# A change to a kernel

A Trainium2 kernel in Tile. Each change is traced through the code before it is run; then its result is given, and at the end why.

## The inputs

From the reference program:

~~~python
D_MODEL = 1024
BATCH = 1
SEQ = 1024
DEPTH = 4
N_MIXERS = 3
EPS = 1e-6
N_GLA = (DEPTH + 2) // 3
N_SGU = (DEPTH + 1) // 3
N_FOX = DEPTH // 3
GLA_HEADS = 4
GLA_DK = D_MODEL // (2 * GLA_HEADS)
GLA_DV = D_MODEL // GLA_HEADS
GLA_KD = GLA_HEADS * GLA_DK
GLA_VD = GLA_HEADS * GLA_DV
GLA_RANK = 16
GLA_NORMALIZER = 16.0
GLA_CHUNK = 64
GLA_IN = 2 * GLA_KD + 2 * GLA_VD + GLA_RANK
SGU_WIDTH = D_MODEL
SGU_GROUPS = 4
SGU_GDIM = SGU_WIDTH // SGU_GROUPS
SGU_CHUNK = 128
SGU_IN = 3 * SGU_WIDTH
FOX_HEADS = 16
FOX_DH = 64
FOX_AD = FOX_HEADS * FOX_DH
FOX_BLOCK = 128
FOX_IN = 4 * FOX_AD + FOX_HEADS
FORGET_BIAS_INIT = 2.0
kernel_name = "hybrid_gla_sgu_fox_trunk"
_drawn_inputs = setup_inputs
def setup_inputs(seed: int = 0) -> dict:
    key = jax.random.key(seed)
    ks = jax.random.split(key, 32)
    D = D_MODEL
    nrm = lambda k, shape, s: jax.random.normal(k, shape, jnp.float32) * s
    return {
        "x": nrm(ks[0], (BATCH, SEQ, D), 1.0),
        "c": nrm(ks[1], (BATCH, D), 1.0),
        "norm_pre_g": 1.0 + nrm(ks[2], (DEPTH, D), 0.1),
        "norm_post_g": 1.0 + nrm(ks[3], (DEPTH, D), 0.1),
        "w_mod": nrm(ks[4], (DEPTH, D, 3 * D), D ** -0.5),
        "b_mod": nrm(ks[5], (DEPTH, 3 * D), 0.01),
        "gla_w_in": nrm(ks[6], (N_GLA, D, GLA_IN), D ** -0.5),
        "gla_w_a2": nrm(ks[7], (N_GLA, GLA_RANK, GLA_KD), GLA_RANK ** -0.5),
        "gla_b_a": nrm(ks[8], (N_GLA, GLA_KD), 0.1),
        "gla_g_head": 1.0 + nrm(ks[9], (N_GLA, GLA_HEADS, GLA_DV), 0.1),
        "gla_w_out": nrm(ks[10], (N_GLA, GLA_VD, D), GLA_VD ** -0.5),
        "sgu_w_in": nrm(ks[11], (N_SGU, D, SGU_IN), D ** -0.5),
        "sgu_ln_g": 1.0 + nrm(ks[12], (N_SGU, SGU_WIDTH), 0.1),
        "sgu_ln_b": nrm(ks[13], (N_SGU, SGU_WIDTH), 0.1),
        "sgu_w_s": nrm(ks[14], (N_SGU, SGU_GROUPS, SGU_CHUNK, SGU_CHUNK), SGU_CHUNK ** -0.5),
        "sgu_b_s": 1.0 + nrm(ks[15], (N_SGU, SGU_GROUPS, SGU_CHUNK), 0.1),
        "sgu_w_out": nrm(ks[16], (N_SGU, SGU_WIDTH, D), SGU_WIDTH ** -0.5),
        "fox_w_in": nrm(ks[17], (N_FOX, D, FOX_IN), D ** -0.5),
        "fox_b_f": FORGET_BIAS_INIT + nrm(ks[18], (N_FOX, FOX_HEADS), 0.1),
        "fox_g_q": 1.0 + nrm(ks[19], (N_FOX, FOX_DH), 0.1),
        "fox_g_k": 1.0 + nrm(ks[20], (N_FOX, FOX_DH), 0.1),
        "fox_w_out": nrm(ks[21], (N_FOX, FOX_AD, D), FOX_AD ** -0.5),
    }
def setup_inputs(seed=0):
    import zlib
    import numpy as np
    out = dict(_drawn_inputs(seed))
    spreads = {}
    factors = {'fox_b_f': 25.896, 'fox_g_q': 2.889, 'fox_g_k': 2.991}
    for name, (base, spread) in spreads.items():
        noise = np.random.default_rng([zlib.crc32(name.encode()), seed]).standard_normal(out[name].shape)
        drawn = base * np.exp(spread * noise) if base else spread * noise
        out[name] = __import__('jax').numpy.asarray(drawn.astype(out[name].dtype))
    for name, factor in factors.items():
        out[name] = (out[name] * factor).astype(out[name].dtype)
    return out
~~~

## The kernel

This version passes the check below.

~~~python
from contextlib import ExitStack
import concourse.bass as bass
import concourse.tile as tile
from concourse import mybir
from concourse.masks import make_identity
from concourse._compat import with_exitstack
F32 = mybir.dt.float32
F32R = mybir.dt.float32r
U32 = mybir.dt.uint32
AF = mybir.ActivationFunctionType
ALU = mybir.AluOpType
AX = mybir.AxisListType
P = 128
SEQ = 1024
D = 1024
NT = SEQ // P
KT = D // P
EPS = 1e-6
BIG = 1.0e30
GLA_H, GLA_DK, GLA_DV = 4, 128, 256
LEVELS = (64, 32, 16, 8, 4, 2, 1)
FOX_H, FOX_DH = 16, 64
class Trunk:
    def __init__(self, ctx, tc, a, out, layers):
        self.tc, self.nc, self.a, self.out, self.layers = tc, tc.nc, a, out, layers
        PS = bass.MemoryType.PSUM
        pool = lambda name, bufs, **kw: ctx.enter_context(tc.tile_pool(name=name, bufs=bufs, **kw))
        self.cp = pool("const", 1)
        self.hp = pool("hp", 1)
        self.wp = pool("wp", 8)
        self.sp = pool("sp", 32)
        self.tp = pool("tp", 2)
        self.mp = pool("mp", 4)
        self.pj = pool("pj", 3, space=PS)
        self.pm = pool("pm", 3, space=PS)
        self.pb = pool("pb", 2, space=PS)
        self.dp = pool("dp", 1, space=bass.MemoryType.DRAM)
        self.n = 0
        self.bg = []
        self.wseq, self.wdone, self.wnext = [], [], 0
    def nm(self, s):
        self.n += 1
        return f"{s}_{self.n}"
    def s2(self, shape, dt=F32):
        return self.sp.tile([P] + shape, dt, tag="s2", name=self.nm("s2"))
    def s2f(self, shape, dt=F32):
        return self.sp.tile([P] + shape, dt, tag="s2", name=self.nm("s2"))
    def small(self, shape, dt=F32, tag="sm", bufs=None):
        return self.mp.tile([P] + shape, dt, tag=tag, name=self.nm(tag), bufs=bufs)
    def ps(self, tag="pj"):
        p = {"pj": self.pj, "pm": self.pm, "pb": self.pb}[tag]
        return p.tile([P, 512], F32, tag=tag, name=self.nm(tag))
    def setup(self):
        nc, cp, a = self.nc, self.cp, self.a
        self.ident = cp.tile([P, P], F32, name="ident")
        make_identity(nc, self.ident)
        self.ones = cp.tile([P, P], F32, name="ones")
        nc.vector.memset(self.ones, 1.0)
        self.half = cp.tile([P, 8], F32, name="neghalf")
        nc.vector.memset(self.half, -0.5)
        self.junk = cp.tile([P, 256], mybir.dt.bfloat16, name="junk")
        L = a["norm_pre_g"].shape[0]
        rows = cp.tile([P, P], F32, name="rows")
        nc.vector.memset(rows, 0.0)
        n = 0
        self.vcol = {}
        def put(key, ap, cnt):
            nonlocal n
            nc.sync.dma_start(out=rows[n:n + cnt, 0:ap.shape[1]], in_=ap)
            self.vcol[key] = n
            n += cnt
        put("c", a["c"].rearrange("b (k p) -> (b k) p", p=P), KT)
        put("gpre", a["norm_pre_g"].rearrange("l (k p) -> (l k) p", p=P), L * KT)
        put("ghead", a["gla_g_head"].rearrange("l h (k p) -> (l h k) p", p=P), 2 * 8)
        put("ba", a["gla_b_a"].rearrange("l (k p) -> (l k) p", p=P), 2 * 4)
        self.vcol["gq"] = n
        nc.sync.dma_start(out=rows[n:n + 1, 0:64], in_=a["fox_g_q"])
        nc.sync.dma_start(out=rows[n:n + 1, 64:128], in_=a["fox_g_q"])
        self.vcol["gk"] = n + 1
        nc.sync.dma_start(out=rows[n + 1:n + 2, 0:64], in_=a["fox_g_k"])
        nc.sync.dma_start(out=rows[n + 1:n + 2, 64:128], in_=a["fox_g_k"])
        n += 2
        put("bf", a["fox_b_f"], 1)
        pt = self.ps("pm")
        nc.tensor.transpose(pt[:, 0:P], rows, self.ident)
        self.vec = cp.tile([P, P], F32, name="vec")
        nc.vector.tensor_copy(self.vec, pt[:, 0:P])
        c0 = self.vcol["c"]
        th = cp.tile([P, KT], F32, name="cth")
        nc.scalar.activation(th, self.vec[:, c0:c0 + KT], AF.Tanh, scale=0.5)
        nc.vector.scalar_tensor_tensor(th, th, 1.0, self.vec[:, c0:c0 + KT], op0=ALU.add, op1=ALU.mult)
        self.cond = cp.tile([P, KT], F32, name="cond")
        nc.vector.tensor_scalar(self.cond, th, 0.5, None, op0=ALU.mult)
        g0 = self.vcol["ghead"]
        self.ghalf = cp.tile([P, 16], F32, name="ghalf")
        nc.vector.tensor_scalar(self.ghalf, self.vec[:, g0:g0 + 16], 0.5, None, op0=ALU.mult)
        self.lmask = cp.tile([P, len(LEVELS), 64], U32, name="lmask")
        mf = self.s2([len(LEVELS), 64])
        nc.vector.memset(mf, 1.0)
        for li, s in enumerate(LEVELS):
            nb = 64 // s
            v = mf[:, li, :].rearrange("p (b s) -> p b s", s=s)
            nc.gpsimd.affine_select(out=v, in_=v, pattern=[[-2 * s, nb], [0, s]], compare_op=ALU.is_ge,
                                    fill=0.0, base=0, channel_multiplier=1)
            nc.gpsimd.affine_select(out=v, in_=v, pattern=[[2 * s, nb], [0, s]], compare_op=ALU.is_ge,
                                    fill=0.0, base=s - 1, channel_multiplier=-1)
        nc.vector.tensor_copy(self.lmask, mf)
        self.hTh = self.hp.tile([P, KT, SEQ], F32R, name="hTh")
        self.hTl = self.hp.tile([P, KT, SEQ], F32R, name="hTl")
        self.xd = [self.dp.tile([SEQ, D], F32, name=f"xd{i}") for i in range(max(1, len(self.layers) - 1))]
        self.yd = [self.dp.tile([SEQ, D], F32, name=f"yd{i}") for i in range(len(self.layers))]
        self.G = [None] * 4
        self.SH = [None] * 4
        self.gg = [None] * 4
    def mod_pieces(self, l, cols, eng, wide=False):
        nc, a = self.nc, self.a
        if cols[0] < 4:
            self.G[l] = self.cp.tile([P, KT], F32, name=f"G{l}")
            self.SH[l] = self.cp.tile([P, KT], F32, name=f"SH{l}")
        else:
            self.gg[l] = self.cp.tile([P, D], F32, tag="gg", name=f"gg{l}", bufs=1)
        G, SH, gg = self.G[l], self.SH[l], self.gg[l]
        pieces = []
        def col(j):
            st = {}
            def begin():
                acc = self.sp.tile([P, 512], F32, tag="md", name=self.nm("md"), bufs=3)
                nc.gpsimd.memset(acc, 0.0)
                nc.sync.dma_start(out=acc[0:1, :], in_=a["b_mod"][l:l + 1, j * 512:(j + 1) * 512])
                st["acc"] = acc
            def step(kp):
                w = [self.s2([512]) if wide else self.sp.tile([P, 512], F32, tag="md", name=self.nm("md"), bufs=3)
                     for _ in range(2)]
                for i in range(2):
                    kt = 2 * kp + i
                    nc.sync.dma_start(out=w[i], in_=a["w_mod"][l, kt * P:(kt + 1) * P, j * 512:(j + 1) * 512])
                    e = eng[j % len(eng)]
                    e.scalar_tensor_tensor(st["acc"], w[i], self.cond[:, kt:kt + 1], st["acc"],
                                           op0=ALU.mult, op1=ALU.add)
            def finish():
                acc = st["acc"]
                if j < 4:
                    pt = self.ps("pm")
                    for i in range(4):
                        nc.tensor.matmul(pt[:, i:i + 1], acc[:, i * P:(i + 1) * P], self.ones[:, 0:1],
                                         start=True, stop=True)
                    k0 = (j % 2) * 4
                    if j < 2:
                        nc.vector.tensor_copy(SH[:, k0:k0 + 4], pt[:, 0:4])
                    else:
                        g0 = self.vcol["gpre"] + l * KT + k0
                        nc.vector.scalar_tensor_tensor(G[:, k0:k0 + 4], pt[:, 0:4], 1.0, self.vec[:, g0:g0 + 4],
                                                       op0=ALU.add, op1=ALU.mult)
                else:
                    cs = (j - 4) * 512
                    gp = self.s2([512])
                    nc.sync.dma_start(out=gp, in_=a["norm_post_g"][l:l + 1, cs:cs + 512].partition_broadcast(P))
                    pt = self.ps("pm")
                    nc.tensor.matmul(pt, self.ones, acc, start=True, stop=True)
                    nc.vector.tensor_tensor(gg[:, cs:cs + 512], pt, gp, op=ALU.mult)
            pieces.append(lambda: (begin(), step(0)))
            for kp in range(1, 4):
                pieces.append((lambda kp: lambda: (step(kp), finish() if kp == 3 else None))(kp))
        for j in cols:
            col(j)
        return pieces
    def background(self, n):
        for _ in range(min(n, len(self.bg))):
            self.bg.pop(0)()
    def load_w(self, srcs):
        nc = self.nc
        ncol = sum(s.shape[1] for s in srcs)
        parts = []
        for p4 in range(2):
            raw = self.wp.tile([P, 4, ncol], F32, tag="wraw", name=self.nm("wraw"), bufs=2)
            c = 0
            for s in srcs:
                w = s.shape[1]
                nc.sync.dma_start(out=raw[:, :, c:c + w],
                                  in_=s[p4 * 512:(p4 + 1) * 512, :].rearrange("(k p) n -> p k n", p=P))
                c += w
            hi = self.wp.tile([P, 4, ncol], F32R, tag="whl", name=self.nm("whi"))
            lo = self.wp.tile([P, 4, ncol], F32R, tag="whl", name=self.nm("wlo"))
            nc.scalar.copy(hi, raw)
            nc.gpsimd.tensor_tensor(lo, raw, hi.bitcast(F32), op=ALU.subtract)
            parts.append((hi, lo))
        return lambda kt: (parts[kt // 4][0][:, kt % 4, :], parts[kt // 4][1][:, kt % 4, :])
    def plan(self, srcs):
        self.wseq.append(srcs)
    def getw(self):
        while len(self.wdone) < min(self.wnext + 2, len(self.wseq)):
            self.wdone.append(self.load_w(self.wseq[len(self.wdone)]))
        w = self.wdone[self.wnext]
        self.wnext += 1
        return w
    def mm3(self, ps, lh, ll, rh, rl, first, last):
        nc = self.nc
        nc.tensor.matmul(ps, lh, rh, start=first, stop=False)
        nc.tensor.matmul(ps, lh, rl, start=False, stop=False)
        nc.tensor.matmul(ps, ll, rh, start=False, stop=last)
    def proj_tok(self, w, t, ncol, c0=0):
        ps = self.ps("pj")
        ts = slice(t * P, (t + 1) * P)
        for kt in range(KT):
            wh, wl = w(kt)
            self.mm3(ps[:, 0:ncol], self.hTh[:, kt, ts], self.hTl[:, kt, ts],
                     wh[:, c0:c0 + ncol], wl[:, c0:c0 + ncol], kt == 0, kt == KT - 1)
        return ps
    def proj_feat(self, w, c0, hf):
        ps = self.ps("pj")
        ts = slice(hf * 512, (hf + 1) * 512)
        for kt in range(KT):
            wh, wl = w(kt)
            self.mm3(ps, wh[:, c0:c0 + P], wl[:, c0:c0 + P], self.hTh[:, kt, ts], self.hTl[:, kt, ts],
                     kt == 0, kt == KT - 1)
        return ps
    def rsq(self, ss, n, scale, bias=EPS):
        nc = self.nc
        r = self.small([n], tag=f"r{n}")
        nc.gpsimd.tensor_scalar(r, ss, scale, bias, op0=ALU.mult, op1=ALU.add)
        nc.gpsimd.tensor_tensor(r, r, self.half[:, 0:1].to_broadcast([P, n]) if n > 8 else self.half[:, 0:n], op=ALU.pow)
        return r
    def entry_a(self, t, xt):
        nc = self.nc
        ss = self.small([1], tag="ss1")
        xn = self.tp.tile([P, D], F32, tag="x", name=self.nm("xn"), bufs=3)
        nc.scalar.activation(xn, xt, AF.Square, accum_out=ss)
        r = self.rsq(ss, 1, 1.0 / D)
        nc.vector.tensor_scalar(xn, xt, r, None, op0=ALU.mult)
        pts = []
        for k4 in range(2):
            pt = self.ps("pm")
            for i in range(4):
                kt = k4 * 4 + i
                nc.tensor.transpose(pt[:, i * P:(i + 1) * P], xn[:, kt * P:(kt + 1) * P], self.ident)
            pts.append(pt)
        return pts
    def entry_b(self, l, t, k4, src, h32):
        nc = self.nc
        G, SH = self.G[l], self.SH[l]
        ks, ts = slice(k4 * 4, (k4 + 1) * 4), slice(t * P, (t + 1) * P)
        for i in range(4):
            kt = k4 * 4 + i
            if i < 2:
                nc.vector.tensor_scalar(h32[:, i, :], src[:, i * P:(i + 1) * P], G[:, kt:kt + 1], SH[:, kt:kt + 1],
                                        op0=ALU.mult, op1=ALU.add)
            else:
                nc.scalar.activation(h32[:, i, :], src[:, i * P:(i + 1) * P], AF.Identity, scale=G[:, kt:kt + 1],
                                     bias=SH[:, kt:kt + 1])
        hi = self.hTh[:, ks, ts]
        nc.scalar.copy(hi, h32)
        e = nc.vector if k4 else nc.gpsimd
        e.tensor_tensor(self.hTl[:, ks, ts], h32, hi.bitcast(F32), op=ALU.subtract)
    def entry(self, l, t, xt):
        for k4, pt in enumerate(self.entry_a(t, xt)):
            self.entry_b(l, t, k4, pt, self.s2([4, P]))
    def plan_out(self, w_out):
        for _ in range(2):
            for cb in range(4):
                self.plan([w_out[:, cb * 256:(cb + 1) * 256]])
    def out_proj(self, li, l, x_src):
        nc = self.nc
        nxt = self.layers[li + 1] if li + 1 < len(self.layers) else None
        for hf in range(2):
            o = [[self.s2([512]) for _ in range(2)] for _ in range(4)]
            ss = [self.small([4], tag="so4", bufs=8) for _ in range(4)]
            for cb in range(4):
                w = self.getw()
                for t in range(4):
                    ps = self.proj_tok(w, hf * 4 + t, 256)
                    nc.vector.tensor_tensor(o[t][cb // 2][:, (cb % 2) * 256:(cb % 2) * 256 + 256], ps[:, 0:256],
                                            self.gg[l][:, cb * 256:(cb + 1) * 256], op=ALU.mult)
                    nc.scalar.activation(self.junk, ps[:, 0:256], AF.Square, accum_out=ss[t][:, cb:cb + 1])
                self.background(1)
            for t in range(4):
                tt = hf * 4 + t
                xt = self.tp.tile([P, D], F32, tag="x", name=self.nm("x"), bufs=3)
                nc.sync.dma_start(out=xt, in_=x_src[tt * P:(tt + 1) * P, :])
                s1 = self.small([1], tag="ss1")
                nc.vector.reduce_sum(s1, ss[t], axis=AX.X)
                r = self.rsq(s1, 1, 1.0 / D)
                for c in range(2):
                    cs = slice(c * 512, (c + 1) * 512)
                    nc.vector.scalar_tensor_tensor(xt[:, cs], o[t][c], r, xt[:, cs], op0=ALU.mult, op1=ALU.add)
                dst = self.out if nxt is None else self.xd[li]
                nc.sync.dma_start(out=dst[tt * P:(tt + 1) * P, :], in_=xt)
                if nxt is not None:
                    self.entry(nxt, tt, xt)
    def split_feat(self, li, kept):
        nc = self.nc
        for hf in range(2):
            ts = slice(hf * 512, (hf + 1) * 512)
            for kt in range(KT):
                if kt in kept:
                    y = kept[kt][hf]
                else:
                    y = self.s2([512])
                    nc.sync.dma_start(out=y, in_=self.yd[li][kt * P:(kt + 1) * P, ts])
                nc.scalar.copy(self.hTh[:, kt, ts], y)
                e = nc.vector if kt % 2 else nc.gpsimd
                e.tensor_tensor(self.hTl[:, kt, ts], y, self.hTh[:, kt, ts].bitcast(F32), op=ALU.subtract)
    def split_tok(self, li, kept, yscale):
        nc = self.nc
        for t in range(NT):
            ts = slice(t * P, (t + 1) * P)
            ya, yb = self.s2([512]), self.s2([256])
            nc.sync.dma_start(out=ya, in_=self.yd[li][ts, 0:512])
            nc.sync.dma_start(out=yb, in_=self.yd[li][ts, 512:768])
            for k4 in range(2):
                pt = self.ps("pm")
                for i in range(4):
                    kt = k4 * 4 + i
                    if kt < 4:
                        src = ya[:, kt * P:(kt + 1) * P]
                    elif kt < 6:
                        src = yb[:, (kt - 4) * P:(kt - 3) * P]
                    else:
                        src = kept[t // 2][:, t % 2, (kt - 6) * P:(kt - 5) * P]
                    nc.tensor.transpose(pt[:, i * P:(i + 1) * P], src, self.ident)
                ks = slice(k4 * 4, k4 * 4 + 4)
                y32 = self.s2([4, P])
                nc.vector.tensor_tensor(y32, pt.rearrange("p (k t) -> p k t", t=P),
                                        yscale[:, ks].unsqueeze(2).to_broadcast([P, 4, P]), op=ALU.mult)
                nc.scalar.copy(self.hTh[:, ks, ts], y32)
                nc.gpsimd.tensor_tensor(self.hTl[:, ks, ts], y32, self.hTh[:, ks, ts].bitcast(F32), op=ALU.subtract)
    def gla(self, li, l, x_src):
        nc, a = self.nc, self.a
        j = l // 3
        w_in, w_out = a["gla_w_in"][j], a["gla_w_out"][j]
        QO, KO, VO, ZO, AO = 0, 512, 1024, 2048, 3072
        wa2 = self.s2([512])[0:16]
        nc.sync.dma_start(out=wa2, in_=a["gla_w_a2"][j])
        alT = [self.s2([512])[0:16] for _ in range(2)]
        q, k, v, b, o, r = {}, {}, {}, {}, {}, {}
        def plan_v(h):
            self.plan([w_in[:, VO + h * 256:VO + (h + 1) * 256]] + ([w_in[:, AO:AO + 16]] if h == 0 else []))
        def plan_qk(h):
            self.plan([w_in[:, QO + h * P:QO + (h + 1) * P], w_in[:, KO + h * P:KO + (h + 1) * P]])
        def plan_z(h):
            self.plan([w_in[:, ZO + h * 256:ZO + (h + 1) * 256]])
        def do_v(h, w, hf):
            ncol = 272 if h == 0 else 256
            if h == 0:
                al = self.small([4, 16], tag="al")
            for t in range(hf * 4, hf * 4 + 4):
                ps = self.proj_tok(w, t, ncol)
                if t % 2 == 0:
                    v[h, t // 2] = self.s2([2, 256])
                nc.scalar.copy(v[h, t // 2][:, t % 2, :], ps[:, 0:256])
                if h == 0:
                    nc.vector.tensor_copy(al[:, t % 4, :], ps[:, 256:272])
            if h == 0:
                pt = self.ps("pm")
                for t in range(4):
                    nc.tensor.transpose(pt[0:16, t * P:(t + 1) * P], al[:, t, :], self.ident)
                nc.vector.tensor_copy(alT[hf], pt[0:16, :])
        def do_qk(h, w, hf):
            ps = self.proj_feat(w, 0, hf)
            q[h, hf] = self.s2([512])
            nc.scalar.activation(q[h, hf], ps, AF.Copy, scale=GLA_DK ** -0.5)
            ps = self.proj_feat(w, P, hf)
            k[h, hf] = self.s2([512])
            nc.vector.tensor_copy(k[h, hf], ps)
        def decay(h, hf):
            ba = self.vec[:, self.vcol["ba"] + j * 4 + h:self.vcol["ba"] + j * 4 + h + 1]
            ps = self.ps("pm")
            nc.tensor.matmul(ps, wa2[:, h * P:(h + 1) * P], alT[hf], start=True, stop=True)
            t1 = self.s2([512])
            nc.scalar.activation(t1, ps, AF.Abs, bias=ba)
            mn = self.s2([512])
            nc.vector.tensor_scalar(mn, ps, ba, 0.0, op0=ALU.add, op1=ALU.min)
            nc.scalar.activation(t1, t1, AF.Exp, scale=-1.0)
            nc.scalar.activation(t1, t1, AF.Ln, bias=1.0)
            nc.vector.tensor_tensor(mn, mn, t1, op=ALU.subtract)
            b[h, hf] = self.s2([512])
            for c in range(4):
                cs = slice(c * P, (c + 1) * P)
                nc.vector.tensor_tensor_scan(b[h, hf][:, cs], self.ones, mn[:, cs], 0.0, op0=ALU.mult, op1=ALU.add)
        IS = 1.0 / 16.0
        state = {}
        def mix(h, hf):
            qh, kh, bh = q[h, hf], k[h, hf], b[h, hf]
            b3 = bh.rearrange("p (c t) -> p c t", t=P)
            qe = self.s2([512])
            nc.scalar.activation(qe, bh, AF.Exp, scale=IS)
            ebl = self.small([4], tag="ebl")
            nc.vector.tensor_copy(ebl, qe.rearrange("p (c t) -> p c t", t=P)[:, :, P - 1])
            nc.gpsimd.tensor_tensor(qe, qe, qh, op=ALU.mult)
            qk = self.s2([512])
            nc.gpsimd.tensor_tensor(qk, qh, kh, op=ALU.mult)
            pa = self.ps("pm")
            for c in range(4):
                nc.tensor.matmul(pa[:, c:c + 1], qk[:, c * P:(c + 1) * P], self.ones[:, 0:1], start=True, stop=True)
            a0 = self.small([4], tag="a0")
            nc.vector.tensor_copy(a0, pa[:, 0:4])
            ke = self.s2([512])
            k3 = ke.rearrange("p (c t) -> p c t", t=P)
            nc.vector.tensor_tensor(k3, b3[:, :, P - 1:P].to_broadcast([P, 4, P]), b3, op=ALU.subtract)
            nc.scalar.activation(ke, ke, AF.Exp, scale=IS)
            nc.gpsimd.tensor_tensor(ke, ke, kh, op=ALU.mult)
            pt = self.ps("pm")
            for c in range(4):
                nc.tensor.transpose(pt[:, c * P:(c + 1) * P], ke[:, c * P:(c + 1) * P], self.ident)
            keT = self.s2([4, P])
            nc.scalar.copy(keT.rearrange("p c d -> p (c d)"), pt)
            ets = []
            for s in LEVELS:
                et = self.s2([512])
                view = lambda ap: ap.rearrange("p (n s) -> p n s", s=2 * s)
                ev, bv, qv, kv = view(et), view(bh), view(qh), view(kh)
                nb = 512 // (2 * s)
                ref = bv[:, :, s - 1:s].to_broadcast([P, nb, s])
                nc.vector.tensor_tensor(ev[:, :, s:], bv[:, :, s:], ref, op=ALU.subtract)
                if s > 1:
                    nc.vector.tensor_tensor(ev[:, :, 0:s], ref, bv[:, :, 0:s], op=ALU.subtract)
                    nc.scalar.activation(et, et, AF.Exp, scale=IS)
                    nc.gpsimd.tensor_tensor(ev[:, :, 0:s], ev[:, :, 0:s], kv[:, :, 0:s], op=ALU.mult)
                else:
                    nc.scalar.activation(ev[:, :, 1:2], ev[:, :, 1:2], AF.Exp, scale=IS)
                nc.vector.tensor_tensor(ev[:, :, s:], ev[:, :, s:], qv[:, :, s:], op=ALU.mult)
                ets.append(et)
            for cp in range(2):
                at = self.tp.tile([P, 2, P], F32, tag="at", name=self.nm("at"), bufs=2)
                for i in range(2):
                    lp = self.ps("pb")
                    c0 = (cp * 2 + i) * P
                    for n, s in enumerate(LEVELS):
                        et = ets[n]
                        lhs = et if s > 1 else kh
                        nc.tensor.matmul(lp[:, n * 64:(n + 1) * 64], lhs[:, c0:c0 + P],
                                         et[:, c0:c0 + P].rearrange("p (n s) -> p n s", s=2 * s)[:, :, s:],
                                         start=True, stop=True)
                    nc.vector.tensor_scalar(at[:, i, :], self.ident, a0[:, cp * 2 + i:cp * 2 + i + 1], None, op0=ALU.mult)
                    for n, s in enumerate(LEVELS):
                        nc.vector.copy_predicated(
                            at[:, i, :].rearrange("p (n s) -> p n s", s=2 * s)[:, :, s:],
                            self.lmask[:, n, :].rearrange("p (n s) -> p n s", s=s),
                            lp[:, n * 64:(n + 1) * 64].rearrange("p (n s) -> p n s", s=s))
                oo = v[h, hf * 2 + cp]
                o[h, hf * 2 + cp] = oo
                if cp == 0:
                    ss = self.small([4], tag="ss4")
                for i in range(2):
                    c = cp * 2 + i
                    cg = hf * 4 + c
                    vt = v[h, cg // 2][:, cg % 2, :]
                    po = self.ps("pm")
                    if cg > 0:
                        nc.tensor.matmul(po[:, 0:256], qe[:, c * P:(c + 1) * P], state[h], start=True, stop=False)
                    nc.tensor.matmul(po[:, 0:256], at[:, i, :], vt, start=cg == 0, stop=True)
                    if cg < NT - 1:
                        pu = self.ps("pm")
                        nc.tensor.matmul(pu[:, 0:256], keT[:, c, :], vt, start=True, stop=True)
                        sn = self.tp.tile([P, 256], F32, tag="st", name=self.nm("st"), bufs=2)
                        if cg == 0:
                            nc.vector.tensor_copy(sn, pu[:, 0:256])
                        else:
                            nc.vector.scalar_tensor_tensor(sn, state[h], ebl[:, c:c + 1], pu[:, 0:256],
                                                           op0=ALU.mult, op1=ALU.add)
                        state[h] = sn
                    nc.scalar.copy(oo[:, i, :], po[:, 0:256])
                    nc.scalar.activation(self.junk[:, 0:256], oo[:, i, :], AF.Square, accum_out=ss[:, c:c + 1])
            r[h, hf] = self.rsq(ss, 4, 1.0 / GLA_DV)
        def gate(h):
            w = self.getw()
            for t in range(NT):
                ps = self.proj_tok(w, t, 256)
                if t % 2 == 0:
                    th = self.s2([2, 256])
                self.silu2(th[:, t % 2, :], ps[:, 0:256])
                oo = o[h, t // 2][:, t % 2, :]
                nc.vector.scalar_tensor_tensor(oo, oo, r[h, t // 4][:, t % 4:t % 4 + 1], th[:, t % 2, :],
                                               op0=ALU.mult, op1=ALU.mult)
                if t % 2 == 1 and h < GLA_H - 1:
                    nc.sync.dma_start(
                        out=self.yd[li][(t - 1) * P:(t + 1) * P, h * 256:(h + 1) * 256].rearrange("(i p) n -> p i n", p=P),
                        in_=o[h, t // 2])
            self.background(2)
        plan_v(0)
        plan_qk(0)
        for h in range(GLA_H):
            if h + 1 < GLA_H:
                plan_v(h + 1)
                plan_qk(h + 1)
            if h < 2:
                plan_z(h)
        plan_z(2)
        plan_z(3)
        self.plan_out(w_out)
        wv, wq = self.getw(), self.getw()
        for hf in range(2):
            do_v(0, wv, hf)
            do_qk(0, wq, hf)
            decay(0, hf)
        for h in range(GLA_H):
            n = h + 1
            if n < GLA_H:
                w = self.getw()
                for hf in range(2):
                    do_v(n, w, hf)
                self.background(2)
            mix(h, 0)
            if n < GLA_H:
                w = self.getw()
                for hf in range(2):
                    do_qk(n, w, hf)
                    decay(n, hf)
                self.background(2)
            mix(h, 1)
            if h < 2:
                gate(h)
        gate(2)
        gate(3)
        g0 = j * 8
        self.split_tok(li, [o[3, i] for i in range(4)], self.ghalf[:, g0:g0 + 8])
        self.out_proj(li, l, x_src)
    def sgu(self, li, l, x_src):
        nc, a = self.nc, self.a
        j = l // 3
        w_in, w_out = a["sgu_w_in"][j], a["sgu_w_out"][j]
        wm = self.s2([4, P])
        nc.sync.dma_start(out=wm, in_=a["sgu_w_s"][j].rearrange("g t s -> t g s"))
        nc.gpsimd.affine_select(out=wm, in_=wm, pattern=[[0, 4], [-1, P]], compare_op=ALU.is_ge, fill=0.0, base=0,
                                channel_multiplier=1)
        wsT = self.s2([4, P])
        pt = self.ps("pm")
        for g in range(4):
            nc.tensor.transpose(pt[:, g * P:(g + 1) * P], wm[:, g, :], self.ident)
        nc.scalar.copy(wsT.rearrange("p g t -> p (g t)"), pt)
        lg, lb = [self.s2([512]) for _ in range(2)], [self.s2([512]) for _ in range(2)]
        for c in range(2):
            cs = slice(c * 512, (c + 1) * 512)
            nc.sync.dma_start(out=lg[c], in_=a["sgu_ln_g"][j:j + 1, cs].partition_broadcast(P))
            nc.sync.dma_start(out=lb[c], in_=a["sgu_ln_b"][j:j + 1, cs].partition_broadcast(P))
        v = [[self.s2([512]) for _ in range(2)] for _ in range(NT)]
        st = [self.small([2, 6], tag="bn", bufs=NT) for _ in range(NT)]
        def do_v(g, w, t):
            ps = self.proj_tok(w, t, 256)
            nc.scalar.activation(v[t][g // 2][:, (g % 2) * 256:(g % 2) * 256 + 256], ps[:, 0:256], AF.Gelu_apprx_tanh)
            if g % 2 == 1:
                nc.vector.bn_stats(st[t][:, g // 2, :], v[t][g // 2])
        def norm(t):
            mv = self.small([2], tag="mv")
            nc.vector.bn_aggr(mv, st[t])
            r = self.rsq(mv[:, 1:2], 1, 1.0)
            for c in range(2):
                nc.vector.tensor_scalar(v[t][c], v[t][c], mv[:, 0:1], r, op0=ALU.subtract, op1=ALU.mult)
                nc.gpsimd.tensor_tensor(v[t][c], v[t][c], lg[c], op=ALU.mult)
                nc.gpsimd.tensor_tensor(v[t][c], v[t][c], lb[c], op=ALU.add)
        bsb = self.s2([4, 1, P])
        nc.sync.dma_start(out=bsb.rearrange("p g o t -> p (g o t)"),
                          in_=a["sgu_b_s"][j:j + 1].rearrange("o g t -> o (g t)").partition_broadcast(P))
        blk = lambda c0: self.plan([w_in[:, c0:c0 + 256]])
        for g in range(4):
            blk(D + g * 256)
        for g in range(4):
            blk(g * 256)
            blk(2 * D + g * 256)
        self.plan_out(w_out)
        w0, w1 = self.getw(), self.getw()
        for hf in range(2):
            for g, w in ((0, w0), (1, w1)):
                for t in range(hf * 4, hf * 4 + 4):
                    do_v(g, w, t)
        for g in (2, 3):
            w = self.getw()
            for t in range(NT):
                do_v(g, w, t)
                if g == 3:
                    norm(t)
            self.background(2)
        for g in range(4):
            y = {}
            w = self.getw()
            for fb in range(2):
                y[fb] = [self.s2([512]) for _ in range(2)]
                for hf in range(2):
                    ps = self.proj_feat(w, fb * P, hf)
                    nc.scalar.activation(y[fb][hf], ps, AF.Gelu_apprx_tanh)
            self.background(2)
            for fb in range(2):
                c0 = (g % 2) * 256 + fb * P
                for hf in range(2):
                    pm = self.ps("pb")
                    for n in range(4):
                        nc.tensor.matmul(pm[:, n * P:(n + 1) * P], v[hf * 4 + n][g // 2][:, c0:c0 + P], wsT[:, g, :],
                                         start=True, stop=True)
                    mx = self.s2([4, P])
                    nc.vector.tensor_tensor(mx, pm.rearrange("p (n t) -> p n t", t=P),
                                            bsb[:, g].to_broadcast([P, 4, P]), op=ALU.add)
                    yt = y[fb][hf]
                    nc.gpsimd.tensor_tensor(yt, yt, mx.rearrange("p n t -> p (n t)"), op=ALU.mult)
            self.zgate(li, self.getw(), g, y, g == 3)
            self.background(2)
        self.split_feat(li, {6: y[0], 7: y[1]})
        self.out_proj(li, l, x_src)
    def zgate(self, li, w, g, y, keep):
        nc = self.nc
        for fb in range(2):
            for hf in range(2):
                ps = self.proj_feat(w, fb * P, hf)
                th = self.s2([512])
                self.silu2(th, ps)
                yt = y[fb][hf]
                nc.vector.scalar_tensor_tensor(yt, yt, 0.5, th, op0=ALU.mult, op1=ALU.mult)
                if not keep:
                    f0 = g * 256 + fb * P
                    nc.sync.dma_start(out=self.yd[li][f0:f0 + P, hf * 512:(hf + 1) * 512], in_=yt)
    def fox(self, li, l, x_src):
        nc, a = self.nc, self.a
        j = l // 3
        w_in, w_out = a["fox_w_in"][j], a["fox_w_out"][j]
        AD = FOX_H * FOX_DH
        nfd = self.dp.tile([FOX_H, SEQ], F32, name=f"nf{l}")
        nfT = [self.s2([512])[0:FOX_H] for _ in range(2)]
        mneg = self.cp.tile([P, P], F32, name=f"mneg{l}")
        nc.gpsimd.memset(mneg, 0.0)
        nc.gpsimd.affine_select(out=mneg, in_=mneg, pattern=[[-1, P]], compare_op=ALU.is_ge, fill=-BIG,
                                base=0, channel_multiplier=1)
        gq = self.small([1], tag="gq", bufs=1)
        nc.vector.tensor_scalar(gq, self.vec[:, self.vcol["gq"]:self.vcol["gq"] + 1], FOX_DH ** -0.5, None, op0=ALU.mult)
        gk = self.vec[:, self.vcol["gk"]:self.vcol["gk"] + 1]
        bf = self.vec[0:FOX_H, self.vcol["bf"]:self.vcol["bf"] + 1]
        def forget(hf, al):
            pt = self.ps("pm")
            for t in range(4):
                nc.tensor.transpose(pt[0:FOX_H, t * P:(t + 1) * P], al[:, t, :], self.ident)
            f = pt[0:FOX_H, :]
            t1, mn = self.s2([512])[0:FOX_H], self.s2([512])[0:FOX_H]
            nc.scalar.activation(t1, f, AF.Abs, bias=bf)
            nc.vector.tensor_scalar(mn, f, bf, 0.0, op0=ALU.add, op1=ALU.min)
            nc.scalar.activation(t1, t1, AF.Exp, scale=-1.0)
            nc.scalar.activation(t1, t1, AF.Ln, bias=1.0)
            nc.vector.tensor_tensor(t1, t1, mn, op=ALU.subtract)
            for c in range(4):
                c0 = c * P
                init = nfT[hf][:, c0 - 1:c0] if c else (nfT[0][:, 511:512] if hf else 0.0)
                nc.vector.tensor_tensor_scan(nfT[hf][:, c0:c0 + P], self.ones[0:FOX_H], t1[:, c0:c0 + P], init,
                                             op0=ALU.mult, op1=ALU.add)
            nc.sync.dma_start(out=nfd[:, hf * 512:(hf + 1) * 512], in_=nfT[hf])
        def raw(w, hf, ncol=256, al=None):
            r = []
            for t in range(hf * 4, hf * 4 + 4):
                ps = self.proj_tok(w, t, ncol)
                if t % 2 == 0:
                    r.append(self.s2([2, 256]))
                nc.scalar.copy(r[-1][:, t % 2, :], ps[:, 0:256])
                if al is not None:
                    nc.vector.tensor_copy(al[:, t % 4, :], ps[:, 256:272])
            return r
        def do_v(g, w, hf):
            al = self.small([4, 16], tag="al") if g == 0 else None
            r = raw(w, hf, 272 if g == 0 else 256, al)
            if g == 0:
                forget(hf, al)
            return r
        def do_qk(w, hf):
            r = raw(w, hf)
            ss = self.small([4, 4], tag="ssq")
            for i in range(2):
                sq = self.s2([2, 256])
                nc.gpsimd.tensor_tensor(sq, r[i], r[i], op=ALU.mult)
                nc.vector.reduce_sum(ss[:, 2 * i:2 * i + 2, :], sq.rearrange("p i (h d) -> p i h d", d=FOX_DH), axis=AX.X)
            rs = self.rsq(ss.rearrange("p t h -> p (t h)"), 16, 1.0 / FOX_DH).rearrange("p (t h) -> p t h", h=4)
            for i in range(2):
                rv = r[i].rearrange("p i (h d) -> p i h d", d=FOX_DH)
                nc.vector.tensor_tensor(rv, rv, rs[:, 2 * i:2 * i + 2, :].unsqueeze(3).to_broadcast([P, 2, 4, FOX_DH]),
                                        op=ALU.mult)
            return r
        own, oth = (slice(0, 64), slice(64, P)), (slice(64, P), slice(0, 64))
        def flip(src, c0, hf, scale):
            pt = self.ps("pm")
            for t in range(4):
                nc.tensor.transpose(pt[:, t * P:(t + 1) * P], src[hf * 2 + t // 2][:, t % 2, c0:c0 + P], self.ident)
            hi = [self.s2([512], F32R) for _ in range(2)]
            for i in range(2):
                nc.scalar.activation(hi[i][own[i]], pt[own[i]], AF.Copy, scale=scale[own[i]])
            return pt, hi
        def flip_q(src, hf):
            pt, hi = flip(src, 0, hf, gq)
            lo = self.s2([512], F32R)
            for i in range(2):
                nc.vector.scalar_tensor_tensor(lo[own[i]], pt[own[i]], gq[own[i]], hi[i][own[i]].bitcast(F32),
                                               op0=ALU.mult, op1=ALU.subtract)
                nc.vector.tensor_copy(hi[i][oth[i]], hi[i][own[i]].bitcast(F32))
            return hi + [lo]
        def flip_k(src, hf):
            pt, hi = flip(src, P, hf, gk)
            for i in range(2):
                nc.vector.scalar_tensor_tensor(hi[i][oth[i]], pt[own[i]], gk[own[i]], hi[i][own[i]].bitcast(F32),
                                               op0=ALU.mult, op1=ALU.subtract)
            return hi
        def attn(pr, qk, v, y):
            ks, nf = [], []
            vc = (pr % 2) * P
            for hb in range(2):
                nh = []
                for c in range(2):
                    n1 = self.s2([512])
                    nc.sync.dma_start(out=n1, in_=nfd[2 * pr + hb:2 * pr + hb + 1, c * 512:(c + 1) * 512].partition_broadcast(P))
                    nh.append(n1)
                nf.append(nh)
            for ib in range(NT):
                if ib % 4 == 0:
                    ks.append(flip_k(qk, ib // 4))
                    qs = flip_q(qk, ib // 4)
                n = ib * P
                qc = slice((ib % 4) * P, (ib % 4 + 1) * P)
                pts = []
                for hb in range(2):
                    p = self.tp.tile([P, D], F32, tag="x", name=self.nm("p"), bufs=3)
                    m = self.small([3], tag="mx")
                    db = self.small([P], tag="db")
                    nc.gpsimd.tensor_tensor(db, nf[hb][ib // 4][:, qc], mneg, op=ALU.add)
                    nm = 0
                    for c in range((n + P + 511) // 512):
                        w = min(512, n + P - c * 512)
                        sp = self.ps("pb")
                        nc.tensor.matmul(sp[:, 0:w], qs[hb][:, qc], ks[c][hb][:, 0:w], start=True, stop=False)
                        nc.tensor.matmul(sp[:, 0:w], qs[2][own[hb], qc], ks[c][hb][own[hb], 0:w], start=False, stop=True)
                        d0 = w if c * 512 + w < n + P else w - P
                        if d0 > 0:
                            nc.vector.tensor_tensor_reduce(p[:, c * 512:c * 512 + d0], sp[:, 0:d0], nf[hb][c][:, 0:d0],
                                                           op0=ALU.add, op1=ALU.max, scale=1.0, scalar=-3.0e38,
                                                           accum_out=m[:, nm:nm + 1])
                            nm += 1
                        if d0 < w:
                            nc.vector.tensor_tensor_reduce(p[:, n:n + P], sp[:, d0:w], db, op0=ALU.add, op1=ALU.max,
                                                           scale=1.0, scalar=-3.0e38, accum_out=m[:, nm:nm + 1])
                            nm += 1
                    ng = self.small([1], tag="ng")
                    nc.vector.tensor_reduce(ng, m[:, 0:nm], axis=AX.X, op=ALU.max, negate=True)
                    ls = self.small([2], tag="ls")
                    nc.scalar.activation(p[:, 0:n + P], p[:, 0:n + P], AF.Exp, bias=ng, accum_out=ls[:, 0:1])
                    nc.vector.reciprocal(ls[:, 1:2], ls[:, 0:1])
                    nc.gpsimd.tensor_scalar(p[:, 0:n + P], p[:, 0:n + P], ls[:, 1:2], 0.0, op0=ALU.mult, op1=ALU.add)
                    ph = []
                    for c in range((n + P + 511) // 512):
                        nb = min(4, ib + 1 - c * 4)
                        pt = self.ps("pm")
                        for b in range(nb):
                            nc.tensor.transpose(pt[:, b * P:(b + 1) * P], p[:, (c * 4 + b) * P:(c * 4 + b + 1) * P], self.ident)
                        ptt = self.s2([512])
                        if c == 0 or hb == 0:
                            nc.scalar.copy(ptt[:, 0:nb * P], pt[:, 0:nb * P])
                        else:
                            nc.vector.tensor_copy(ptt[:, 0:nb * P], pt[:, 0:nb * P])
                        ph.append(ptt)
                    pts.append(ph)
                po = self.ps("pm")
                for jb in range(ib + 1):
                    for hb in range(2):
                        nc.tensor.matmul(po[own[hb], 0:P], v[jb // 2][:, jb % 2, vc + hb * 64:vc + hb * 64 + 64],
                                         pts[hb][jb // 4][:, (jb % 4) * P:(jb % 4 + 1) * P], start=jb == 0, stop=jb == ib)
                nc.vector.tensor_copy(y[ib // 4][:, qc], po[:, 0:P])
        def plan_v(g):
            self.plan([w_in[:, 2 * AD + g * 256:2 * AD + (g + 1) * 256]] + ([w_in[:, 4 * AD:4 * AD + 16]] if g == 0 else []))
        def plan_qk(p):
            self.plan([w_in[:, p * P:(p + 1) * P], w_in[:, AD + p * P:AD + (p + 1) * P]])
        def plan_z(g):
            self.plan([w_in[:, 3 * AD + g * 256:3 * AD + (g + 1) * 256]])
        NP = FOX_H // 2
        plan_v(0)
        plan_qk(0)
        for p in range(NP):
            if p + 1 < NP:
                if p % 2:
                    plan_v((p + 1) // 2)
                plan_qk(p + 1)
            if p % 2:
                plan_z(p // 2)
        self.plan_out(w_out)
        wv, wq = self.getw(), self.getw()
        v, qk = [], []
        for hf in range(2):
            v += do_v(0, wv, hf)
            qk += do_qk(wq, hf)
        for p in range(NP):
            if p % 2 == 0:
                y = {0: [self.s2([512]) for _ in range(2)], 1: [self.s2([512]) for _ in range(2)]}
            if p + 1 < NP:
                if p % 2:
                    w = self.getw()
                    v2 = do_v((p + 1) // 2, w, 0) + do_v((p + 1) // 2, w, 1)
                w = self.getw()
                qk2 = do_qk(w, 0) + do_qk(w, 1)
                self.background(3)
            attn(p, qk, v, y[p % 2])
            if p % 2:
                self.zgate(li, self.getw(), p // 2, y, p == NP - 1)
                v = v2
            qk = qk2
        self.split_feat(li, {6: y[0], 7: y[1]})
        self.out_proj(li, l, x_src)
    def silu2(self, dst, ps):
        nc = self.nc
        nc.scalar.activation(dst, ps, AF.Tanh, scale=0.5)
        nc.vector.scalar_tensor_tensor(dst, dst, 1.0, ps, op0=ALU.add, op1=ALU.mult)
    def run(self):
        nc = self.nc
        self.setup()
        x = self.a["x"][0]
        l0 = self.layers[0]
        xts, raw = {}, []
        def load_x(t):
            xts[t] = self.tp.tile([P, D], F32, tag="x", name=self.nm("x"), bufs=3)
            nc.sync.dma_start(out=xts[t], in_=x[t * P:(t + 1) * P, :])
        def first(t):
            row = []
            for pt in self.entry_a(t, xts[t]):
                r = self.s2([4, P])
                nc.scalar.copy(r.rearrange("p k t -> p (k t)"), pt)
                row.append(r)
            raw.append(row)
        load_x(0)
        pcs = self.mod_pieces(l0, (0, 2, 1, 3), [nc.vector], True)
        for t in range(NT):
            first(t)
            if t + 1 < NT:
                load_x(t + 1)
            for _ in range(4):
                if pcs:
                    pcs.pop(0)()
        for t in range(NT):
            for k4 in range(2):
                r = raw[t][k4]
                self.entry_b(l0, t, k4, r.rearrange("p k t -> p (k t)"), r)
        src = x
        for li, l in enumerate(self.layers):
            self.bg += self.mod_pieces(l, range(4, 6), [nc.vector])
            if li + 1 < len(self.layers):
                self.bg += self.mod_pieces(self.layers[li + 1], range(4), [nc.vector])
            getattr(self, ("gla", "sgu", "fox")[l % 3])(li, l, src)
            if li < len(self.xd):
                src = self.xd[li]
@with_exitstack
def trunk(ctx, tc, a, out, layers=(0, 1, 2, 3)):
    Trunk(ctx, tc, a, out, layers).run()
_INS = ["x", "c", "norm_pre_g", "norm_post_g", "w_mod", "b_mod", "gla_w_in", "gla_w_a2", "gla_b_a", "gla_g_head",
        "gla_w_out", "sgu_w_in", "sgu_ln_g", "sgu_ln_b", "sgu_w_s", "sgu_b_s", "sgu_w_out", "fox_w_in", "fox_b_f",
        "fox_g_q", "fox_g_k", "fox_w_out"]
def kernel(**inputs):
    import numpy as _np
    import concourse.bacc as _bacc
    from concourse.bass_utils import run_bass_kernel_spmd as _run
    nc = _bacc.Bacc("TRN2", target_bir_lowering=False, num_devices=1)
    arrays, a = {}, {}
    for name in _INS:
        v = _np.ascontiguousarray(inputs[name])
        arrays[f"in_{name}"] = v
        a[name] = nc.dram_tensor(f"in_{name}", v.shape, mybir.dt.from_np(v.dtype), kind="ExternalInput").ap()
    out = nc.dram_tensor("out_0", (1, SEQ, D), F32, kind="ExternalOutput").ap()
    with tile.TileContext(nc, schedule_with_timeline_sim=True) as tc:
        trunk(tc, a, out[0])
    r = _run(nc, [arrays], core_ids=[0])
    return r.results[0]["out_0"]
~~~

## The check

Each version is built for the chip and then run in the instruction-level simulator with its race detector on. The run must end, and the outputs must be finite and agree with the reference within bounds. A version can fail by a data race, a semaphore race, a deadlock, NaN or inf, wrong values, a read of memory that it has not written, or a refusal by the build. The simulator fills memory that was never written with NaN and refuses most reads of bytes that still belong to an earlier tile. Tile gives a tile its slot at its first write; tiles of one tag take their slots in the order in which the code first writes them, while other ready work may be reordered; a deadlock over slots is found when the kernel is built.

## Change 1, to the kernel above

~~~diff
--- before.py
+++ after.py
@@ -812,16 +812,14 @@
                 nc.scalar.copy(r.rearrange("p k t -> p (k t)"), pt)
                 row.append(r)
             raw.append(row)
-        load_x(0)
-        pcs = self.mod_pieces(l0, (0, 2, 1, 3), [nc.vector], True)
+        for t in range(2):
+            load_x(t)
+        for pc in self.mod_pieces(l0, (0, 2, 1, 3), [nc.vector], True):
+            pc()
         for t in range(NT):
+            if t >= 2:
+                load_x(t)
             first(t)
-            if t + 1 < NT:
-                load_x(t + 1)
-            for _ in range(4):
-                if pcs:
-                    pcs.pop(0)()
-        for t in range(NT):
             for k4 in range(2):
                 r = raw[t][k4]
                 self.entry_b(l0, t, k4, r.rearrange("p k t -> p (k t)"), r)
~~~

### Trace

1. The diff has one hunk, inside `run`.
 - Removed: `load_x(0)`, the `pcs` list, and the loop that ran `first(t)`, then `load_x(t + 1)`, then up to four modulation pieces.
 - Added: `for t in range(2): load_x(t)`, which touches tag "x" of `tp` (bufs=3).
 - Added: `for pc in self.mod_pieces(l0, (0, 2, 1, 3), [nc.vector], True): pc()`, which touches tag "md" (3), tag "s2" (32), PSUM tag "pm" (3), `G[0]` and `SH[0]`.
 - Added: `if t >= 2: load_x(t)` ahead of `first(t)`, again on tag "x".
 - Removed: the second `for t in range(NT):` header, so `entry_b` now runs in the trip that made `raw[t]`. This touches `raw`, `hTh`, `hTl`, `G` and `SH`.
 No shape, index or semaphore is written by hand.

2. Python names and trip counts. `load_x` runs for t = 0 and 1 before the loop, then for 2 to 7 inside it, so each of the eight tiles is loaded once. `first(0)` and `first(1)` find `xts[0]` and `xts[1]`. `first(2)` finds `xts[2]`, filled on the line above it. `raw.append(row)` makes `raw` length t+1 before `raw[t][k4]` is read, and `row` has two entries because `entry_a` returns two `pts`. Names and counts close.

3. Modulation pieces. `mod_pieces` returns 16 closures, four per column, in column order 0, 2, 1, 3. The old code popped four per t, so all 16 ran in t = 0 to 3, in this same order. Could `step` meet an accumulator that does not exist? `pieces.append(lambda: (begin(), step(0)))` sets `st["acc"]` first, and `st` belongs to one call of `col(j)`. `finish` runs only at `kp == 3`. Each column is therefore complete before the next one begins, with the same sums in the same order.

4. Does `entry_b` read G or SH before they are written? Columns 0 and 1 write `SH[:, 0:4]` and `SH[:, 4:8]`; columns 2 and 3 write `G[:, 0:4]` and `G[:, 4:8]`. All four `finish` calls are now traced before the loop. `entry_b(l0, 0, 0, ...)` reads `G[:, kt:kt + 1]` with kt 0 to 3, and k4 = 1 reads kt 4 to 7. All eight columns have a writer earlier in the code, and the dependency is tracked through the tile's access history. The early `entry_b` is covered.

5. Tag "x", three slots, by first write. The order is x0, x1, xn0, xn1, x2, xn2, x3, xn3, and so on to x7, xn7.
 - x0 takes slot A, x1 slot B, and xn0 (the Square write in `first(0)`) slot C.
 - xn1 needs a release: x0's last reader is `nc.vector.tensor_scalar(xn, xt, r, ...)` in `first(0)`, which waits only on xn0 and r. Slot A frees.
 - x2 can take C after the eight transposes of xn0. xn2 can take B after `first(1)` has read x1.
 - Middle trip: x5 follows xn4's transposes or an earlier release; xn5 needs x4 to have been read, which `first(4)` does.
 - Last trip: x7 and xn7 follow in the same way, and nothing later in the loop must precede them.
 At each allocation, the tiles still needed number at most two: the loaded x and, in the opening, the second prefetch. Could x1 held across all 16 pieces block one of them? The pieces take no "x" tile. No cycle arises.

6. Tag "s2", 32 slots. In the old form, raw rows were read by `entry_b` only after every `first` in the code's order, 16 tiles in all, in the same tag as the weight tiles. Now the order is `mf`, then 32 weight tiles from the wide pieces (4 columns × 4 steps × 2), then 16 raw tiles. `mf` ends at `nc.vector.tensor_copy(self.lmask, mf)`. A weight tile ends at its one `scalar_tensor_tensor`, whose other inputs are `self.cond`, from setup, and `acc`. The 32nd tile does not wait on any raw tile. Raw tiles then end at the `hTl` subtraction of their own `entry_b`, which needs only G, SH and the tile. `entry_b` in this path allocates no extra s2 because `h32` is `r` itself. Pressure falls and no slot wait points forward.

7. Tag "md", three slots. Under `wide=True` only `acc` uses it: four accumulators in sequence, each released after the four matmuls of its `finish`. The fourth waits for the first, which is traced earlier. The memset over all of `acc` followed by the row-0 DMA is unchanged, so all 128 partitions are defined before `acc[:, i * P:(i + 1) * P]` is a matmul operand. This closes.

8. PSUM "pm", three slots of one bank. Four `finish` calls each take one and release it after the vector read. Then each `entry_a` takes two, and both are copied out by `nc.scalar.copy(r..., pt)` before the next t. Does `entry_b` hold a bank? Its source here is the SBUF tile `r`, not `pt`, so no. In `finish`, four matmuls with `start=True` share a bank on disjoint columns; each clears the written-bits without clearing data, and none accumulates afterwards, so the PSUM rule in the Trainium skill leaves the earlier columns readable.

9. In-place work in `entry_b`. `src` is a view of `r` and `h32` is `r`, so block i is read and rewritten at identical addresses by vector (i < 2) or scalar (i ≥ 2). The offsets match exactly: `i * P` in the flat view is `[:, i, :]`. The skill warns about partially overlapping operands in the two-port mode; here the overlap is total, with equal halves, so each port reads the element it writes. Every block precedes `nc.scalar.copy(hi, h32)` by a tracked dependency.

10. New neighbours on the engines. `entry_b(t)` now sits between `first(t)` and `first(t+1)`. The gpsimd subtraction for k4 = 0 precedes the next `rsq`, also on gpsimd, but they touch different tiles (`hTl`, `r` against `r1`, `ss1`). Pool-to-Pool reads inside `rsq` are as traced before, with waits inserted by the framework. `hTh[:, ks, ts]` is written once per (t, k4), disjointly, and all 16 blocks are written before the first `proj_tok`.

11. Small tags. "ss1" and "r1" have four slots each, and each tile dies within its own `entry_a`. The loads of x2 and later now sit behind the weight loads, which costs time and nothing else.

12. Weighing. No arithmetic changed order or operands. The riskiest new access is the `entry_b` read of G and SH in trip 0, closed by running all pieces before the loop; next is xn1's slot in "x", closed by `first(0)`'s last read of x0. No fault was found, so the forecast is a version that passes.

Verdict before the run: it passes the check (chance of passing: 96 in 100).

### Result

The version passed the check.

## Why change 1 passed

A near version deadlocked:

~~~text
DeadlockException: Deadlock detected!
Tile xn_47_284 (needed by I-285, InstActivation from kernel.py::227) is waiting for a slot of tag 'x' of pool 'tp' (bufs=3); all of that tag's slots are held by x_3_143, x_4_145, x_5_147.
Tile wraw_160_974 (needed by I-975, InstDMACopy from kernel.py::179) is waiting for a slot of tag 'wraw' of pool 'wp' (bufs=2); all of that tag's slots are held by wraw_122_592, wraw_125_598.
Tile whi_123_594 (needed by I-596, InstTensorCopy from kernel.py::184) is waiting for a slot of tag 'whl' of pool 'wp' (bufs=8); all of that tag's slots are held by whi_111_567, whi_114_574, whi_117_581, whi_120_588, wlo_112_568, wlo_115_575, wlo_118_582, wlo_121_589.
[cut]
~~~

From that version to this one:

~~~diff
--- before.py
+++ after.py
@@ -813,10 +813,10 @@
                 row.append(r)
             raw.append(row)
-        for t in range(3):
+        for t in range(2):
             load_x(t)
         for pc in self.mod_pieces(l0, (0, 2, 1, 3), [nc.vector], True):
             pc()
         for t in range(NT):
-            if t >= 3:
+            if t >= 2:
                 load_x(t)
             first(t)
~~~

The easiest place to break is tag "x" of `tp`, which has three slots shared by the loaded rows and by `xn`. `load_x(0)` and `load_x(1)` fill two before any `first`. The third is left for `xn` in `entry_a`, first written by `nc.scalar.activation(xn, xt, AF.Square, accum_out=ss)`. That instruction reads x0, and `nc.vector.tensor_scalar(xn, xt, r, ...)` reads it last, so x0 cannot release its slot until xn0 has one. From then on each `load_x(t)` comes just before its `first(t)`, and earlier tiles die by their own reads: x by the `tensor_scalar`, xn by the transposes.

The near run shows what `range(2)` prevents. With `range(3)`, the message says `xn_47_284`, needed by I-285, waits while `x_3_143, x_4_145, x_5_147` hold all slots. Those are the three prefetched rows. x0 waits for the instruction that waits for x0's slot. The `wraw` and `whl` waits printed are likely downstream, since the first projection needs `hTh`, which needs `first`.

The rule comes from the code and the message: prefetched tiles plus the tile their first reader must write cannot exceed `bufs`. The other reordering is safe because the pieces run before any `entry_b` reads G and SH.

The trace in hindsight. Step 5 decided it: it ordered the first writes as x0, x1, xn0, xn1, x2, gave xn0 slot C, and freed slot A at `first(0)`'s last read of x0. Recounted: eight loads, 16 pieces, 32 weight tiles, 16 raw tiles, four accumulators on three "md" slots. The pass settles the doubts on slots and on G and SH for the simulator; chip behaviour is not run. Step 12 ranked the G and SH read above the slot count, although the near version shows the slot count to be the tighter margin. Steps 7 to 11 rest on printed lines.

To carry over. When a change prefetches more tiles of a tag that their first consumer also writes to, count the tiles held before that consumer runs and check that a slot of `bufs` remains for its output.
